# A change to a kernel

A Trainium2 kernel in raw Bass. Each change is traced through the code before it is run; then its result is given, and at the end why.

## The inputs

From the reference program:

~~~python
D_MODEL = 1024
BATCH = 1
SEQ = 512
DEPTH = 1
CHUNK = 64
N_HEADS = D_MODEL // 128
HEAD_DIM = 64
ATT_W = N_HEADS * HEAD_DIM
Q_BLOCK = 128
CONV_C = D_MODEL // 2
CONV_K = 31
PEER_HEADS = 8
PEER_DK = 128
PEER_DHALF = PEER_DK // 2
N_KEYS = 128
N_EXPERTS = N_KEYS * N_KEYS
PEER_TOPK = 16
PEER_BLOCK = 128
ALPHA = (2.0 * DEPTH) ** 0.25
BETA = (8.0 * DEPTH) ** -0.25
LN_EPS = 1e-5
SPLIT_SIZES = (ATT_W, ATT_W, ATT_W, N_HEADS, CONV_C, CONV_C, D_MODEL, D_MODEL)
IN_WIDTH = int(sum(SPLIT_SIZES))
kernel_name = "hybrid_fox_conformer_peer_block"
_drawn_inputs = setup_inputs
def setup_inputs(seed: int = 0) -> dict:
    key = jax.random.key(seed)
    ks = jax.random.split(key, 24)
    f32 = jnp.float32
    nrm = lambda k, shp: jax.random.normal(k, shp, f32)
    L, D = DEPTH, D_MODEL
    return {
        "x": nrm(ks[0], (BATCH, SEQ, D)),
        "c": nrm(ks[1], (BATCH, D)),
        "w_mod": nrm(ks[2], (L, D, 6 * D)) * (0.5 * D ** -0.5),
        "b_mod": nrm(ks[3], (L, 6 * D)) * 0.02,
        "w_in": nrm(ks[4], (L, D, IN_WIDTH)) * D ** -0.5,
        "b_f": jax.random.uniform(ks[5], (L, N_HEADS), f32, 1.0, 5.0),
        "conv_w": nrm(ks[6], (L, CONV_K, CONV_C)) * CONV_K ** -0.5,
        "conv_b": nrm(ks[7], (L, CONV_C)) * 0.02,
        "conv_ln_g": 1.0 + 0.02 * nrm(ks[8], (L, CONV_C)),
        "conv_ln_b": 0.02 * nrm(ks[9], (L, CONV_C)),
        "w_attn_out": nrm(ks[10], (L, ATT_W, D)) * (ATT_W ** -0.5 * BETA),
        "w_conv_out": nrm(ks[11], (L, CONV_C, D)) * (CONV_C ** -0.5 * BETA),
        "w_out": nrm(ks[12], (L, D, D)) * (D ** -0.5 * BETA),
        "ln1_g": 1.0 + 0.02 * nrm(ks[13], (L, D)),
        "ln1_b": 0.02 * nrm(ks[14], (L, D)),
        "peer_wq": nrm(ks[15], (L, D, PEER_HEADS * PEER_DK)) * D ** -0.5,
        "peer_sub_keys": nrm(ks[16], (L, 2, N_KEYS, PEER_DHALF)) * PEER_DHALF ** -0.5,
        "peer_u": nrm(ks[17], (L, N_EXPERTS, D)) * D ** -0.5,
        "peer_v": nrm(ks[18], (L, N_EXPERTS, D)) * BETA,
        "ln2_g": 1.0 + 0.02 * nrm(ks[19], (L, D)),
        "ln2_b": 0.02 * nrm(ks[20], (L, D)),
    }
def setup_inputs(seed=0):
    import zlib
    import numpy as np
    out = dict(_drawn_inputs(seed))
    spreads = {}
    factors = {'conv_b': 3.061, 'conv_ln_g': 3.967, 'conv_ln_b': 4.261, 'ln2_g': 2.835, 'ln2_b': 2.949}
    for name, (base, spread) in spreads.items():
        noise = np.random.default_rng([zlib.crc32(name.encode()), seed]).standard_normal(out[name].shape)
        drawn = base * np.exp(spread * noise) if base else spread * noise
        out[name] = __import__('jax').numpy.asarray(drawn.astype(out[name].dtype))
    for name, factor in factors.items():
        out[name] = (out[name] * factor).astype(out[name].dtype)
    return out
~~~

## The kernel

This version passes the check below. Parts that the changes do not touch are left out, as marked.

~~~python
from contextlib import ExitStack
import concourse.bass as bass
from concourse import mybir
F32 = mybir.dt.float32
F32R = mybir.dt.float32r
I32 = mybir.dt.int32
U32 = mybir.dt.uint32
ALU = mybir.AluOpType
ACT = mybir.ActivationFunctionType
AX = mybir.AxisListType.X
P = 128
D = 1024
T = 512
KD = D // P
TT = T // P
HEADS = 8
DH = 64
AW = HEADS * DH
AT = AW // P
CC = 512
CT = CC // P
TAPS = 31
PH = 8
NK = 128
TOPK = 16
HK = PH * TOPK
MODT = 6 * D // P
# ... lines 28 to 30 left out
HALF = D // 2
Q0, K0, F0, V0, C0, G0 = 0, 4, 8, 9, 13, 21
Y0, O0, W0, NBLK = 37, 45, 53, 61
RAW = 4
SPL = 3
STREAM = [("mod", m) for m in range(16)]
# ... lines 37 to 40 left out
AT_STREAM = {e: s for s, e in enumerate(STREAM)}
RECTS = [(0, 1, 16), (1, 1, 8), (2, 2, 5), (4, 4, 3), (8, 8, 1)]
NCAND = sum(na * nb for _, na, nb in RECTS)
CH = NK
GR = 8
LEAD = 16
# ... lines 47 to 52 stand in the diff
        KB = 1024
        base = (nc.sbuf_base + 31) // 32 * 32
        def sb(name, shape, dt, kb):
            return nc.alloc_sbuf_tensor_at(name, shape, dt, offset=base + int(kb * KB))
        def sem(name):
            return ctx.enter_context(nc.semaphore(name))
        bank = [ctx.enter_context(nc.psum_tensor(f"bank{i}", [P, 512], F32)) for i in range(8)]
# ... lines 60 to 79 left out
        gb = sb("gb", [P, KD, T], F32, 165)
        xn = sb("xn", [P, TT, D], F32, 149)
        uraw = sb("uraw", [P, KD, T], F32, 165)
        attT = sb("attT", [P, AT, T], F32, 181)
        frow = sb("frow", [HEADS, 4, T], F32, 189)
        cs = sb("cs", [P, D], F32, 197)
# ... lines 86 to 94 stand in the diff
        vraw = sb("vraw", [P, VR, HALF], F32, 168)
        vhi = sb("vhi", [P, VR, HALF], F32R, 176)
# ... lines 97 to 107 stand in the diff
        xfin = sb("xfin", [P, TT, D], F32, 72)
        rows2 = sb("rows2", [P, 3, D], F32, 88)
        cur = [201 * KB]
        def small(name, shape, dt):
            n = 4
            for s in shape[1:]:
                n *= s
            t = nc.alloc_sbuf_tensor_at(name, shape, dt, offset=base + cur[0])
            cur[0] += (n + 31) // 32 * 32
            return t
        ident = small("ident", [P, P], F32)
        iota = small("iota", [P, NK], F32)
        consts = small("consts", [P, P], F32)
        modc = small("modc", [P, MODT], F32)
        bmod = small("bmod", [P, MODT], F32)
        convw = small("convw", [P, CT, TAPS], F32)
        convv = small("convv", [P, 3, CT], F32)
        bf = small("bf", [HEADS, 1], F32)
        stats = small("stats", [P, TT, 2, 6], F32)
# ... lines 127 to 157 stand in the diff
        c_in = sem("c_in")
        raw_in = [sem(f"raw_in{i}") for i in range(RAW)]
        raw_free = sem("raw_free")
        blk_hi = sem("blk_hi")
        blk_lo = sem("blk_lo")
        blk_mm = sem("blk_mm")
        dch = sem("dch")
        ach = sem("ach")
        pch = sem("pch")
        const_r = sem("const_r")
# ... lines 168 to 217 left out
        sc_mm = sem("sc_mm")
        sc_read = sem("sc_read")
        gate_sub = sem("gate_sub")
        gate_exp = sem("gate_exp")
# ... lines 222 to 233 stand in the diff
        u_mm = sem("u_mm")
        gel_r = sem("gel_r")
        w_mul = sem("w_mul")
# ... lines 237 to 248 left out
        alone = sem("alone")
        class Chain:
            def __init__(self, eng, s):
                self.eng, self.s, self.n, self.turn = eng, s, 0, 0
            def link(self, ins):
                self.n += 1
                ins.then_inc(self.s, 1)
                self.eng.wait_ge(self.s, self.turn + self.n)
                if not isinstance(self.turn, int):
                    self.eng.sem_inc(alone, 1)
        def need(eng, s, value):
            if not isinstance(value, int) or value > 0:
                eng.wait_ge(s, value)
# ... lines 262 to 277 left out
        NG = CH // GR
        block = ctx.enter_context(nc.Block())
        @block.sync
        def _(sp):
            sp.dma_start(xres[:], x_pt).then_inc(x_in, 16)
            sp.dma_start(cs[:], cb.broadcast_to([P, D])).then_inc(c_in, 16)
            for dst, src in ((bmod[:], b_modc), (bf[:], b_fc), (convw[:], conv_wc), (convv[:], conv_vec)):
                sp.dma_start(dst, src).then_inc(small_in, 16)
            def stream(s):
                kind, n = STREAM[s]
                if s >= RAW:
                    sp.wait_ge(raw_free, s - RAW + 1)
                sp.dma_start(raw[:, s % RAW, :], w_modt[n] if kind == "mod" else wblk[n]).then_inc(raw_in[s % RAW], 16)
# ... lines 291 to 293 left out
            sp.wait_ge(f_ready, 1)
            for h in range(HEADS):
                sp.dma_start(qa[DH:DH + 1, h, :], frow[h:h + 1, 0, :]).then_inc(aug_in, 16)
                sp.dma_start(ka[DH + 1:DH + 2, h, :], frow[h:h + 1, 1, :]).then_inc(aug_in, 16)
            for s in range(s_f, s_y):
                stream(s)
            sp.wait_ge(o_mm, HEADS)
            sp.dma_start(xres[:], x_pt).then_inc(x_again, 16)
            for i in range(2):
                sp.dma_start(rows1[:, 1 + i, :], rows[i:i + 1].broadcast_to([P, D])).then_inc(row_in, 16)
            for s in range(s_y, len(STREAM)):
                stream(s)
            sp.wait_ge(const_r, 2)
# ... lines 307 to 309 left out
            def load_u(c, slot):
                need(sp, u_lo, c - RAW + 1)
                src = u_t[c] if isinstance(c, int) else u_t[bass.ds(c, 1)].rearrange("o p d -> (o p) d")
                sp.dma_start(raw[:, slot, :], src).then_inc(u_in[slot], 16)
            def load_v(g, k, half):
                n, c = half * GR + k, GR * g + k
                need(sp, v_lo, 16 * g + n - VR + 1)
                src = v_half[c, half] if isinstance(c, int) else \
# ... lines 318 to 327 stand in the diff
                        if with_u:
                            load_u(GR * g + LEAD + k, k % RAW)
# ... lines 330 to 341 stand in the diff
                sp.dma_start(rows2[:, 1 + i, :], rows[2 + i:3 + i].broadcast_to([P, D])).then_inc(fin_in, 16)
            for t in range(TT):
                sp.wait_ge(y_r, t + 1)
                sp.dma_start(out[t * P:(t + 1) * P, :], xfin[:, t, :]).then_inc(y_out, 16)
            sp.wait_ge(y_out, 16 * TT)
        @block.gpsimd
        def _(pool):
            ch = Chain(pool, pch)
# ... lines 350 to 355 left out
            nc.gpsimd.memset(hc[:, :, 0:TAPS - 1], 0.0).then_inc(const_r, 1)
# ... lines 357 to 364 left out
            ch.link(nc.gpsimd.tensor_scalar(conv[:, i, :], hc[:, i, 0:T], convw[:, i, 0:1], convv[:, 0, i:i + 1],
                                            ALU.mult, ALU.add))
            for k in range(1, TAPS):
# ... lines 368 to 401 stand in the diff
        def _(act):
            ch = Chain(act, ach)
            def hi(n):
                s = AT_STREAM[("w", n)]
                act.wait_ge(raw_in[s % RAW], 16 * (s // RAW + 1))
                need(act, blk_mm, n - SPL + 1)
                nc.scalar.activation(whi[:, n % SPL, :], raw[:, s % RAW, :], ACT.Copy).then_inc(blk_hi, 1)
# ... lines 409 to 411 left out
            def act_parts(first):
                for kd in range(KD):
                    act.wait_ge(u_raw, first + kd + 1)
                    nc.scalar.activation(act_hi[:, kd, :], uraw[:, kd, :], ACT.Copy).then_inc(a_hi, 1)
# ... lines 416 to 421 left out
            for n in range(G0):
                hi(n + 2)
                if n < F0:
                    act.wait_ge(blk_mm, n + 1)
                    dst = qa if n < K0 else ka
                    for r in range(2):
                        ins = nc.scalar.activation(dst[0:DH, 2 * (n % 4) + r, :],
                                                   bank[z_bank[n]][r * DH:(r + 1) * DH, :], ACT.Copy,
                                                   scale=DH ** -0.5 if n < K0 else 1.0)
                    ins.then_inc(z_act, 1)
# ... lines 432 to 440 left out
                elif n >= C0 and (n - C0) % 2 == 1:
                    i = (n - C0) // 2
                    act.wait_ge(blk_mm, n + 1)
# ... lines 444 to 506 left out
            for n in range(W0, NBLK):
                if n + 2 < NBLK:
                    hi(n + 2)
                act.wait_ge(blk_mm, n + 1)
                nc.scalar.activation(qT[:, n - W0, :], bank[(n - W0) % 2][:, :], ACT.Copy).then_inc(z_act, 1)
            def part_u(c, slot):
# ... lines 513 to 547 stand in the diff
            def part_v(g, n):
                act.wait_ge(v_in[n % VR], 16 * (4 * g + n // VR + 1))
                need(act, v_mm, 16 * g + n - VR + 1)
                nc.scalar.activation(vhi[:, n % VR, :], vraw[:, n % VR, :], ACT.Copy).then_inc(v_hi, 1)
            def group(g, par, with_u, last):
                for k in range(GR):
                    cu = GR * g + LEAD + k
                    if with_u:
                        part_u(cu, k)
                    if k == 0:
                        part_w(GR * g + GR - 1, GR - 1)
                    part_v(g, k)
                    if with_u and k:
                        gelu(cu - 1, par * GR + k - 1)
                part_v(g, 8)
                part_v(g, 9)
                if with_u:
                    gelu(GR * g + LEAD + GR - 1, par * GR + GR - 1)
                part_v(g, 10)
                for k in range(GR):
                    if k + 11 < 16:
                        part_v(g, k + 11)
                    if k and not last:
# ... lines 571 to 579 stand in the diff
            group(NG - 1, 1, False, True)
            root(4)
        @block.vector
        def _(dve):
            ch = Chain(dve, dch)
# ... lines 585 to 589 left out
            def entry():
                s = done[0]
                kind, n = STREAM[s]
                dve.wait_ge(raw_in[s % RAW], 16 * (s // RAW + 1))
                if kind == "mod":
                    nc.vector.scalar_tensor_tensor(out=raw[:, s % RAW, :], in0=raw[:, s % RAW, :], scalar=1.0,
                                                   in1=cs[:], op0=ALU.mult, op1=ALU.mult,
                                                   accum_out=modc[:, n:n + 1]).then_inc(raw_free, 1)
                else:
                    dve.wait_ge(blk_hi, n + 1)
                    nc.vector.tensor_tensor(wlo[:, n % SPL, :], raw[:, s % RAW, :],
                                            whi[:, n % SPL, :].bitcast(F32), ALU.subtract).then_inc(raw_free, 1)
                done[0] += 1
            def norm(src, dst, roots):
# ... lines 604 to 610 left out
                nc.vector.tensor_scalar(sq[:, 0, :], mv[:, :, 1], EPS, None, ALU.add).then_inc(var_r, 1)
# ... lines 612 to 621 left out
            def modulate(sh, sc, first):
                for kd in range(KD):
                    dve.wait_ge(xT_mm, first + kd + 1)
                    nc.vector.tensor_scalar(uraw[:, kd, :], bank[kd][:, :], modc[:, sc + kd:sc + kd + 1],
                                            modc[:, sh + kd:sh + kd + 1], ALU.mult, ALU.add).then_inc(u_raw, 1)
# ... lines 627 to 738 left out
            for n in range(Y0, O0):
                until(n + 2)
                if (n - Y0) % 2 == 1:
# ... lines 742 to 753 left out
                    for r in range(2):
                        m = 2 * j + r
                        dve.wait_ge(a_hi, KD + m + 1)
# ... lines 757 to 798 left out
            modulate(24, 32, KD)
            until(NBLK - 1)
            def low_u(c, slot):
# ... lines 802 to 818 stand in the diff
                for o, w, i in zip(top, spare, idx):
# ... lines 820 to 833 stand in the diff
                    off = 0
                    for a, na, nb in RECTS:
                        shape = [P, PH, na, nb]
                        last = nc.vector.tensor_tensor(
                            dst[:, :, off:off + na * nb].rearrange("p h (a b) -> p h a b", b=nb),
                            src[:, :, 0, a:a + na].unsqueeze(3).broadcast_to(shape),
# ... lines 840 to 914 stand in the diff
                nc.vector.tensor_tensor(el[:, k, :], wf[:, k % 2, :], eh[:, k, :].bitcast(F32),
                                        ALU.subtract).then_inc(w_lo, 1)
            def low_v(g, n):
# ... lines 918 to 920 left out
            def add(g, half, first):
                for t in range(TT):
                    dve.wait_ge(pv_mm, 8 * g + 4 * half + t + 1)
                    need(dve, pv_add, 8 * g + 4 * half + t - 7)
                    dst = acc[:, t, half * HALF:(half + 1) * HALF]
                    if first:
                        nc.vector.tensor_copy(dst, bank[2 + t][:, :]).then_inc(pv_add, 1)
                    else:
                        nc.vector.tensor_tensor(dst, dst, bank[2 + t][:, :], ALU.add).then_inc(pv_add, 1)
            def group(g, par, with_u, first, last, last_row=False):
                for k in range(GR):
                    if with_u:
                        low_u(GR * g + LEAD + k, k)
                    if k == 0:
                        weigh(g, GR - 1, par * GR + GR - 1)
                        low_w(g, GR - 1)
                    low_v(g, k)
                    if k == 0 and first is not True:
                        add(g - 1, 1, first == "second")
                if last:
                    dve.wait_ge(w_mul, CH)
                    diagonals(dg2, 40)
                for n in range(8, 11):
                    low_v(g, n)
                add(g, 0, first is True)
                if last:
                    gate_row(rows2[:, 0, :], 0, 2)
                for k in range(GR):
                    if k + 11 < 16:
                        low_v(g, k + 11)
                    if k and not last:
# ... lines 952 to 964 stand in the diff
            group(NG - 1, 1, False, False, True)
            add(NG - 1, 1, False)
            dve.wait_ge(fin_in, 48)
            dve.wait_ge(g_row, 2)
            dve.wait_ge(pv_add, 8 * NG)
# ... lines 970 to 980 left out
            for t in range(TT):
                nc.vector.tensor_tensor(xfin[:, t, :], acc[:, t, :], rows2[:, 2, :], ALU.add).then_inc(y_r, 1)
        @block.tensor
        def _(pe):
            mm = nc.tensor.matmul
# ... lines 986 to 989 left out
            def transposes(turn):
                pe.wait_ge(xn_r, turn)
# ... lines 992 to 996 left out
            def low_ready(n):
                pe.wait_ge(raw_free, AT_STREAM[("w", n)] + 1)
            def tile(n, o):
# ... lines 1000 to 1004 left out
                last.then_inc(blk_mm, 1)
            def rows_block(n, b, o0):
                low_ready(n)
                for kk in range(2):
                    kd = 2 * b + kk
# ... lines 1010 to 1080 left out
            for n in range(Y0, O0):
# ... lines 1082 to 1091 left out
                last.then_inc(blk_mm, 1)
                pe.wait_ge(blk_mm, n + 1)
# ... lines 1094 to 1103 left out
            pe.wait_ge(a_lo, 2 * KD)
            for half in range(2):
                for b in range(4):
                    rows_block(O0 + 4 * half + b, b, 4 * half)
                pe.wait_ge(blk_mm, O0 + 4 * half + 4)
                pe.nop().then_inc(o1_mm, 1)
            transposes(2)
            pe.wait_ge(a_lo, 3 * KD)
            for h in range(PH):
                need(pe, z_act, len(by_act) + h - 1 if h > 1 else 0)
# ... lines 1114 to 1158 stand in the diff
                pe.wait_ge(w_lo, GR * g + k + 1)
                for t in range(TT):
                    if k == 0:
                        need(pe, pv_add, 8 * g + 4 * half + t - 3)
# ... lines 1163 to 1171 left out
            def group(g, with_u, last=False):
                for k in range(GR):
                    if with_u:
                        first_product(GR * g + LEAD + k, k)
                    second_product(g, k, 0)
                if last:
# ... lines 1178 to 1186 stand in the diff
            group(NG - 1, False, True)
def kernel(**inputs):
    import numpy as np
    import concourse.bacc as _bacc
# ... lines 1191 to 1200 left out
    gates = cbc + CC
# ... lines 1202 to 1232 left out
~~~

## The check

Each version is built for the chip and then run in the instruction-level simulator with its race detector on. The run must end, and the outputs must be finite and agree with the reference within bounds. A version can fail by a data race, a semaphore race, a deadlock, NaN or inf, wrong values, a read of memory that it has not written, or a refusal by the build. The simulator fills memory that was never written with NaN and refuses most reads of bytes that still belong to an earlier tile.

## Change 1, to the kernel above

~~~diff
--- before.py
+++ after.py
@@ -47,6 +47,11 @@
 TB = 64
 NTB = T // TB
 TOK = 4
+NBT = P // TOK
+OH = 4
+PRE_T, PRE_G = 8, 4
+PRE = TT * (PRE_T + PRE_G)
+PS = 12
 VR = 4
 def build(nc, x, cb, b_modc, w_modt, wblk, b_fc, conv_wc, conv_vec, keys_t, u_t, v_tab, rows, out):
     with ExitStack() as ctx:
@@ -86,9 +91,11 @@
         ptmp = sb("ptmp", [P, T], F32, 189)
         rbc = sb("rbc", [P, 4, T], F32, 189)
         qT = sb("qT", [P, PH, T], F32, 72)
+        gelz = sb("gelz", [P, PS, T], F32, 88)
         gel = sb("gel", [P, LEAD, T], F32, 88)
+        gback = sb("gback", [P, 4, 2, T], F32, 72)
         stage = sb("stage", [P, 2, NK, TB], F32, 120)
-        eq = sb("eq", [P, 2 * TOPK, NCAND], F32, 120)
+        eq = sb("eq", [P, 2, TOPK, NCAND], F32, 192)
         acc = sb("acc", [P, TT, D], F32, 120)
         eh = sb("eh", [P, GR, T], F32R, 136)
         el = sb("el", [P, GR, T], F32R, 152)
@@ -97,11 +104,9 @@
         vlo = sb("vlo", [P, VR, HALF], F32R, 184)
         gring = sb("gring", [P, 2, NTB, 2, TB], F32, 192)
         wf = sb("wf", [P, 2, T], F32, 56)
-        sc2 = sb("sc2", [P, 2 * PH, NK], F32, 184)
-        oneJ = sb("oneJ", [P, 2, TOK, NK], F32, 184)
-        oneI = sb("oneI", [P, 2, TOK, NK], F32, 188)
-        selT = sb("selT", [P, 3, T], F32, 192)
-        selI = sb("selI", [P, 2, T], I32, 68)
+        sc2 = sb("sc2", [P, 2 * PH, NK], F32, 112)
+        one = [sb(f"one{i}", [P, 2, TOK, NK], F32, kb) for i, kb in enumerate((184, 188, 112, 116))]
+        selT = sb("selT", [P, 3, P], F32, 199)
         outg = sb("outg", [P, TT, D], F32, 149)
         dg1 = sb("dg1", [P, KD, P], F32, 189)
         dg2 = sb("dg2", [P, KD, P], F32, 100)
@@ -127,31 +132,23 @@
         mv = small("mv", [P, TT, 2], F32)
         sq = small("sq", [P, 4, TT], F32)
         att_s = small("att_s", [P, 4, TT], F32)
-        jsel = small("jsel", [P, TOK], F32)
         assert cur[0] <= nc.sbuf_usable_end - base, cur[0]
         mask = sb("mask", [P, T], F32, 85.5)
-        keys = sb("keys", [P, 2 * NK], F32, 200)
-        tk = [120 + 7]
-        def scratch(name, shape, dt):
-            n = 4
-            for s in shape[1:]:
-                n *= s
-            t = sb(name, shape, dt, tk[0])
-            tk[0] += (n + 1023) // 1024
-            return t
-        sv = scratch("sv", [P, PH, 2, TOPK], F32)
-        si = scratch("si", [P, PH, 2, TOPK], U32)
-        sif = scratch("sif", [P, PH, 2, TOPK], F32)
-        cand = scratch("cand", [P, PH, NCAND], F32)
-        cand2 = scratch("cand2", [P, PH, NCAND], F32)
-        ecand = scratch("ecand", [P, PH, NCAND], F32)
-        cv = scratch("cv", [P, PH, TOPK], F32)
-        pos = scratch("pos", [P, PH, TOPK], U32)
-        posf = scratch("posf", [P, PH, TOPK], F32)
-        sel = scratch("sel", [P, 2, PH, TOPK], F32)
-        gsum = scratch("gsum", [P, 2, PH], F32)
-        assert tk[0] <= 168
+        keys = sb("keys", [P, 2 * NK], F32, 56)
+        sv = sb("sv", [P, PH, 2, TOPK], F32, 57)
+        si = sb("si", [P, PH, 2, TOPK], U32, 58)
+        sif = sb("sif", [P, PH, 2, TOPK], F32, 59)
+        cv = sb("cv", [P, PH, TOPK], F32, 68)
+        pos = sb("pos", [P, PH, TOPK], U32, 68.5)
+        posf = sb("posf", [P, PH, TOPK], F32, 69)
+        sel = sb("sel", [P, 2, PH, TOPK], F32, 69.5)
+        gsum = sb("gsum", [P, 2, PH], F32, 70.5)
+        selI = sb("selI", [P, 2, P], I32, 71)
+        cand = sb("cand", [P, PH, NCAND], F32, 184)
+        cand2 = sb("cand2", [P, PH, NCAND], F32, 186)
+        ecand = sb("ecand", [P, PH, NCAND], F32, 188)
         gates_dram = nc.dram_tensor("gates_by_key", [NTB, P, NK, TB], F32, kind="Internal").ap()
+        gel_dram = nc.dram_tensor("gelu_ahead", [PRE // 4, P, 4, T], F32, kind="Internal").ap()
         x1_dram = nc.dram_tensor("x_after_first", [TT, P, D], F32, kind="Internal").ap()
         small_in = sem("small_in")
         x_in = sem("x_in")
@@ -222,12 +219,15 @@
         sel_r = sem("sel_r")
         selT_mm = sem("selT_mm")
         selT_sb = sem("selT_sb")
-        sel_all = sem("sel_all")
-        oneJ_r = sem("oneJ_r")
-        oneI_r = sem("oneI_r")
+        eq_r = sem("eq_r")
+        eqm_r = sem("eqm_r")
+        one_r = sem("one_r")
+        onem_r = sem("onem_r")
         gt_mm = sem("gt_mm")
         gt_sb = sem("gt_sb")
         stage_out = [sem(f"stage_out{i}") for i in range(2)]
+        gel_out = sem("gel_out")
+        back_in = [sem(f"back_in{i}") for i in range(4)]
         u_in = [sem(f"u_in{i}") for i in range(RAW)]
         u_hi = sem("u_hi")
         u_lo = sem("u_lo")
@@ -318,10 +318,27 @@
                     v_half[bass.ds(c, 1), half].rearrange("o e d -> (o e) d")
                 sp.dma_start(vraw[:, n % VR, :], src).then_inc(v_in[n % VR], 16)
             sp.wait_ge(raw_free, len(STREAM))
-            for c in range(LEAD):
+            def store_gel(m, slot):
+                sp.wait_ge(gel_out, 16 * m + 16)
+                sp.wait_ge(gel_r, 4 * m + 4)
+                dst = gel_dram[m] if isinstance(m, int) else \
+                    gel_dram[bass.ds(m, 1)].rearrange("o p c t -> (o p) c t")
+                sp.dma_start(dst, gelz[:, 4 * slot:4 * slot + 4, :]).then_inc(gel_out, 16)
+            sp.sem_inc(gel_out, 16)
+            for c in range(PRE_T):
                 load_u(c, c % RAW)
+            store_gel(0, 0)
+            with sp.Fori(0, TT - 1) as it:
+                for i in range(PS // 4):
+                    for j in range(4):
+                        load_u(12 * it + (PRE_T + 4 * i + j), j)
+                    store_gel(3 * it + (1 + i), (1 + i) % 3)
+            for c in range(PRE - 4, PRE):
+                load_u(c, c % RAW)
+            for m in range(PRE // 4 - 2, PRE // 4):
+                store_gel(m, m % 3)
             for i in range(2):
-                sp.wait_ge(stage_out[i], 16 * NTB // 2)
+                sp.wait_ge(stage_out[i], 16 * (NTB // 2 + 1))
             def pair(it, with_u):
                 for g in (2 * it, 2 * it + 1):
                     for k in range(GR):
@@ -330,12 +347,12 @@
                         load_v(g, k, 0)
                     for k in range(GR):
                         load_v(g, k, 1)
-            pair(0, True)
-            with sp.Fori(1, NG // 2 - 1) as it:
+            for it in range(PRE // GR // 2):
+                pair(it, GR * 2 * it + LEAD >= PRE)
+            with sp.Fori(PRE // GR // 2, NG // 2 - 1) as it:
                 pair(it, True)
             pair(NG // 2 - 1, False)
             sp.wait_ge(w_mul, CH)
-            sp.wait_ge(sc_mm, TT)
             sp.wait_ge(x1_out, 16)
             sp.dma_start(xfin[:], x1_dram.rearrange("t p d -> p t d")).then_inc(fin_in, 16)
             for i in range(2):
@@ -368,34 +385,41 @@
                 ch.link(nc.gpsimd.tensor_scalar(ptmp[:], hc[:, i, k:k + T], convw[:, i, k:k + 1], None, ALU.mult))
                 ch.link(nc.gpsimd.tensor_tensor(conv[:, i, :], conv[:, i, :], ptmp[:], ALU.add))
             pool.nop().then_inc(conv_p, 1)
-            pool.wait_ge(raw_free, AT_STREAM[("mod", MODT - 1)] + 1)
-            nc.gpsimd.memset(keys[:], 0.0).then_inc(const_r, 1)
             pool.wait_ge(x1_r, TT)
             pool.dma_start(x1_dram.rearrange("t p d -> p t d"), xres[:]).then_inc(x1_out, 16)
-            pool.wait_ge(sel_all, 1)
-            def one_hot(n, b):
-                need(pool, oneJ_r, n)
-                nc.gpsimd.tensor_copy(jsel[:], selT[:, 1, bass.ds(n * TOK, TOK)]).then_inc(pch, 1)
-                pool.wait_ge(pch, ch.n + n + 1)
-                need(pool, gt_mm, n - 1)
-                pool.sem_inc(alone, 1)
-                for j in range(TOK):
-                    ins = nc.gpsimd.tensor_scalar(oneJ[:, b, j, :], iota[:], jsel[:, j:j + 1], None, ALU.is_equal)
-                ins.then_inc(oneJ_r, 1)
-            one_hot(0, 0)
-            one_hot(1, 1)
-            with pool.Fori(1, T // TOK // 2) as it:
-                one_hot(2 * it, 0)
-                one_hot(2 * it + 1, 1)
+            pool.wait_ge(blk_mm, NBLK)
+            nc.gpsimd.memset(keys[:], 0.0).then_inc(const_r, 1)
+            def by_expert(t):
+                for h in range(PH):
+                    pool.wait_ge(eq_r, 8 * t + (h + 1))
+                    nc.gpsimd.tensor_tensor(eq[:, h % 2], eq[:, h % 2],
+                                            ecand[:, h, :].unsqueeze(1).broadcast_to([P, TOPK, NCAND]),
+                                            ALU.mult).then_inc(eqm_r, 1)
+            def by_gate(t):
+                for b in range(NBT):
+                    pool.wait_ge(one_r, NBT * t + (b + 1))
+                    row = one[b % OH][:, 1]
+                    nc.gpsimd.tensor_tensor(row, row,
+                                            selT[:, 2, b * TOK:(b + 1) * TOK].unsqueeze(2).broadcast_to([P, TOK, NK]),
+                                            ALU.mult).then_inc(onem_r, 1)
+            by_expert(0)
+            with pool.Fori(0, TT - 1) as it:
+                by_expert(it + 1)
+                by_gate(it)
+            by_gate(TT - 1)
             for i in range(2):
-                pool.wait_ge(stage_out[i], 16 * NTB // 2)
+                pool.wait_ge(stage_out[i], 16 * (NTB // 2 + 1))
             def load_g(pr, slot):
                 need(pool, w_mul, 2 * pr - 2)
                 src = gates_dram[:, :, bass.ds(2 * pr, 2), :].rearrange("b p i t -> p b i t")
                 pool.dma_start(gring[:, slot], src).then_inc(g_in[slot], 16)
-            load_g(0, 0)
-            load_g(1, 1)
-            with pool.Fori(1, CH // 4) as it:
+            for pr in range(PRE // 2):
+                load_g(pr, pr % 2)
+                if pr == 0:
+                    pool.wait_ge(gel_out, 16 * (PRE // 4 + 1))
+                pool.dma_start(gback[:, pr % 4], gel_dram[pr // 2, :, 2 * (pr % 2):2 * (pr % 2) + 2, :]
+                               ).then_inc(back_in[pr % 4], 16)
+            with pool.Fori(PRE // 4, CH // 4) as it:
                 load_g(2 * it, 0)
                 load_g(2 * it + 1, 1)
         @block.scalar
@@ -513,35 +537,56 @@
                 act.wait_ge(u_in[slot % RAW], 16 * (c // RAW + 1) if isinstance(c, int) else 4 * c + 16 - 4 * (slot % RAW))
                 need(act, u_mm, c - 1)
                 nc.scalar.activation(whi[:, slot % 2, :], raw[:, slot % RAW, :], ACT.Copy).then_inc(u_hi, 1)
-            def gelu(c, slot):
+            def gelu(c, slot, buf=gel):
                 act.wait_ge(u_mm, c + 1)
-                need(act, w_mul, c - LEAD + 1)
-                nc.scalar.activation(gel[:, slot, :], bank[slot % 2][:, :], ACT.Gelu_apprx_tanh).then_inc(gel_r, 1)
-            for t in range(TT):
-                for j in range(4):
-                    c = 4 * t + j
-                    part_u(c, c)
-                    if c:
-                        gelu(c - 1, c - 1)
-                act.wait_ge(gate_sub, t + 1)
-                nc.scalar.activation(sel[:, 1, :, :], cv[:], ACT.Exp).then_inc(gate_exp, 1)
-            gelu(LEAD - 1, LEAD - 1)
-            def gates(n, b, s, t0):
-                act.wait_ge(gt_mm, n + 1)
-                dst = stage[:, s, :, bass.ds(t0, TOK)].rearrange("p i t -> p t i")
-                nc.scalar.activation(dst, bank[2 + b][:, :].rearrange("p (t i) -> p t i", t=TOK),
+                if buf is gel:
+                    act.wait_ge(w_mul, c - LEAD + 1)
+                nc.scalar.activation(buf[:, slot, :], bank[slot % 2][:, :], ACT.Gelu_apprx_tanh).then_inc(gel_r, 1)
+            def ahead(c, p, last=False):
+                if not isinstance(c, int) or c:
+                    if (p - 1) % 4 == 0:
+                        act.wait_ge(gel_out, 4 * (c - 1 - (p - 1) % 4) - 16 if not isinstance(c, int)
+                                    else max(16, 4 * (c - 1) - 16))
+                    gelu(c - 1, (p - 1) % PS, gelz)
+                if not last:
+                    part_u(c + 1, (p + 1) % PS)
+            def gates(t, b):
+                s, t0 = b // (TB // TOK), b % (TB // TOK) * TOK
+                if t0 == 0:
+                    act.wait_ge(stage_out[s], 16 * t + 16)
+                act.wait_ge(gt_mm, NBT * t + (b + 1 + OH))
+                nc.scalar.activation(stage[:, s, :, t0:t0 + TOK].rearrange("p i t -> p t i"),
+                                     bank[2 + b % 2][:, :].rearrange("p (t i) -> p t i", t=TOK),
                                      ACT.Copy).then_inc(gt_sb, 1)
-            per = TB // TOK
-            for tb in range(NTB):
-                s = tb % 2
-                need(act, stage_out[s], 16 * (tb // 2))
-                with act.Fori(0, per // 2) as it:
-                    for b in range(2):
-                        gates(2 * it + (tb * per + b), b, s, it * 2 * TOK + b * TOK)
-                act.wait_ge(gt_sb, (tb + 1) * per)
-                act.dma_start(gates_dram[tb], stage[:, s]).then_inc(stage_out[s], 16)
+                if t0 == TB - TOK:
+                    act.wait_ge(gt_sb, NBT * t + (b + 1 + 2))
+                    dst = gates_dram[2 * t + s] if isinstance(t, int) else \
+                        gates_dram[bass.ds(2 * t + s, 1)].rearrange("o p i t -> (o p) i t")
+                    act.dma_start(dst, stage[:, s]).then_inc(stage_out[s], 16)
+            def selecting(t, c0, p0):
+                for j in range(PRE_T):
+                    ahead(c0 + j, p0 + j)
+                    if j == 5:
+                        act.wait_ge(gate_sub, t + 1)
+                        nc.scalar.activation(sel[:, 1, :, :], cv[:], ACT.Exp).then_inc(gate_exp, 1)
+            def laying(t, c0, p0, last):
+                for b in range(NBT):
+                    if b % 8 == 1:
+                        ahead(c0 + b // 8, p0 + b // 8, last and b > NBT - 8)
+                    gates(t, b)
+            act.sem_inc(gt_sb, 2)
             for i in range(2):
-                act.wait_ge(stage_out[i], 16 * NTB // 2)
+                act.sem_inc(stage_out[i], 16)
+            part_u(0, 0)
+            selecting(0, 0, 0)
+            with act.Fori(0, TT - 1) as it:
+                selecting(it + 1, 12 * it + PRE_T, PRE_T)
+                laying(it, 12 * it + 2 * PRE_T, 2 * PRE_T, False)
+            laying(TT - 1, PRE - PRE_G, PRE - PRE_G, True)
+            act.wait_ge(gel_out, 16 * (PRE // 4))
+            gelu(PRE - 1, (PRE - 1) % PS, gelz)
+            for i in range(2):
+                act.wait_ge(stage_out[i], 16 * (NTB // 2 + 1))
             def part_w(c, k):
                 act.wait_ge(w_mul, c + 1)
                 nc.scalar.activation(eh[:, k, :], wf[:, k % 2, :], ACT.Copy).then_inc(w_hi, 1)
@@ -571,9 +616,9 @@
                         part_w(GR * g + GR + k - 1, k - 1)
             for k in range(GR - 1):
                 part_w(k, k)
-            group(0, 0, True, False)
-            group(1, 1, True, False)
-            with act.Fori(1, NG // 2 - 1) as it:
+            for g in range(PRE // GR):
+                group(g, g % 2, GR * g + LEAD >= PRE, False)
+            with act.Fori(PRE // GR // 2, NG // 2 - 1) as it:
                 group(2 * it, 0, True, False)
                 group(2 * it + 1, 1, True, False)
             group(NG - 2, 0, False, False)
@@ -802,17 +847,20 @@
                 dve.wait_ge(u_hi, c + 1)
                 nc.vector.tensor_tensor(wlo[:, slot % 2, :], raw[:, slot % RAW, :],
                                         whi[:, slot % 2, :].bitcast(F32), ALU.subtract).then_inc(u_lo, 1)
-            def rest(lists, wide, top, idx, spare, free=None):
+            def best(lists, top, idx, spare, between, free=None):
                 for o, v in zip(top, lists):
                     last = nc.vector.max(o[:, 0:8], v)
                 link(last)
+                between()
                 for o, v, i in zip(top, lists, idx):
                     nc.vector.max_index(i[:, 0:8], o[:, 0:8], v)
+                between()
                 for o, v, w in zip(top, lists, spare):
                     last = nc.vector.match_replace(w, o[:, 0:8], v, NEG)
                 link(last)
                 if free is not None:
                     nc.vector.nop().then_inc(free, 1)
+                between()
                 for o, w in zip(top, spare):
                     last = nc.vector.max(o[:, 8:16], w)
                 link(last)
@@ -820,14 +868,20 @@
                     last = nc.vector.max_index(i[:, 8:16], o[:, 8:16], w)
                 link(last)
             both = [(h, s) for h in range(PH) for s in range(2)]
-            def select(t):
+            heads = range(PH)
+            def select(t, c0, p0):
+                split = [0]
+                def ahead():
+                    if split[0] < PRE_T:
+                        split[0] += 1
+                        low_u(c0 + split[0], (p0 + split[0]) % PS)
+                ahead()
                 dve.wait_ge(sc_mm, t + 1)
                 dve.sem_inc(alone, 1)
-                rest([bank[4 + h // 2][:, (h % 2) * 256 + s * NK:(h % 2) * 256 + (s + 1) * NK] for h, s in both], NK,
+                best([bank[4 + h // 2][:, (h % 2) * 256 + s * NK:(h % 2) * 256 + (s + 1) * NK] for h, s in both],
                      [sv[:, h, s, :] for h, s in both], [si[:, h, s, :] for h, s in both],
-                     [sc2[:, 2 * h + s, :] for h, s in both], sc_read)
-                low_u(4 * t, 0)
-                low_u(4 * t + 1, 1)
+                     [sc2[:, 2 * h + s, :] for h, s in both], ahead, sc_read)
+                ahead()
                 link(nc.vector.tensor_copy(sif[:], si[:]))
                 link(nc.vector.tensor_scalar(sif[:, :, 0, :], sif[:, :, 0, :], float(NK), None, ALU.mult))
                 for src, dst in ((sv, cand), (sif, ecand)):
@@ -840,75 +894,84 @@
                             src[:, :, 1, 0:nb].unsqueeze(2).broadcast_to(shape), ALU.add)
                         off += na * nb
                 link(last)
-                heads = range(PH)
-                rest([cand[:, h, :] for h in heads], NCAND, [cv[:, h, :] for h in heads],
-                     [pos[:, h, :] for h in heads], [cand2[:, h, :] for h in heads])
+                best([cand[:, h, :] for h in heads], [cv[:, h, :] for h in heads],
+                     [pos[:, h, :] for h in heads], [cand2[:, h, :] for h in heads], lambda: None)
+                ahead()
                 nc.vector.tensor_copy(posf[:], pos[:])
                 link(nc.vector.tensor_copy(gsum[:, 1, :], cv[:, :, 0]))
                 nc.vector.tensor_tensor(cv[:], cv[:], gsum[:, 1, :].unsqueeze(2).broadcast_to([P, PH, TOPK]),
                                         ALU.subtract).then_inc(gate_sub, 1)
-                low_u(4 * t + 2, 2)
-                low_u(4 * t + 3, 3)
-                for h in range(0, PH, 2):
-                    shape = [P, 2, TOPK, NCAND]
-                    e3 = eq[:]
-                    for r in range(2):
-                        last = nc.vector.tensor_tensor(
-                            e3[:, r * TOPK:(r + 1) * TOPK, :],
-                            posf[:, h + r, :].unsqueeze(2).broadcast_to([P, TOPK, NCAND]),
-                            iota[:, 0:NCAND].unsqueeze(1).broadcast_to([P, TOPK, NCAND]), ALU.is_equal)
-                    link(last)
-                    for r in range(2):
-                        last = nc.vector.tensor_tensor(
-                            e3[:, r * TOPK:(r + 1) * TOPK, :], e3[:, r * TOPK:(r + 1) * TOPK, :],
-                            ecand[:, h + r, :].unsqueeze(1).broadcast_to([P, TOPK, NCAND]), ALU.mult)
-                    link(last)
-                    link(nc.vector.tensor_reduce(sel[:, 0, h:h + 2, :].rearrange("p h k -> p (h k)"), e3, AX, ALU.add))
+                def compare(h):
+                    shape = [P, TOPK, NCAND]
+                    nc.vector.tensor_tensor(eq[:, h % 2], posf[:, h, :].unsqueeze(2).broadcast_to(shape),
+                                            iota[:, 0:NCAND].unsqueeze(1).broadcast_to(shape),
+                                            ALU.is_equal).then_inc(eq_r, 1)
+                compare(0)
+                compare(1)
+                for h in heads:
+                    if h % 4 == 1:
+                        ahead()
+                    dve.wait_ge(eqm_r, 8 * t + (h + 1))
+                    link(nc.vector.tensor_reduce(sel[:, 0, h, :], eq[:, h % 2], AX, ALU.add))
+                    if h + 2 < PH:
+                        compare(h + 2)
                 dve.wait_ge(gate_exp, t + 1)
                 link(nc.vector.tensor_reduce(gsum[:, 0, :], sel[:, 1, :, :], AX, ALU.add))
                 link(nc.vector.reciprocal(gsum[:, 1, :], gsum[:, 0, :]))
                 nc.vector.tensor_tensor(sel[:, 1, :, :], sel[:, 1, :, :],
                                         gsum[:, 1, :].unsqueeze(2).broadcast_to([P, PH, TOPK]),
                                         ALU.mult).then_inc(sel_r, 1)
+                while split[0] < PRE_T:
+                    ahead()
+            def transposed(t):
                 dve.wait_ge(selT_mm, t + 1)
-                nc.vector.tensor_copy(selT[:, 0, bass.ds(t * P, P)], bank[2][:, 0:P])
-                link(nc.vector.tensor_copy(selT[:, 2, bass.ds(t * P, P)], bank[2][:, P:2 * P]))
+                nc.vector.tensor_copy(selT[:, 2, :], bank[2][:, P:2 * P])
+                link(nc.vector.tensor_copy(selI[:, 0, :], bank[2][:, 0:P]))
+                link(nc.vector.tensor_scalar(selI[:, 1, :], selI[:, 0, :], NK - 1, None, ALU.bitwise_and))
+                link(nc.vector.tensor_scalar(selI[:, 0, :], selI[:, 0, :], NK.bit_length() - 1, None,
+                                             ALU.logical_shift_right))
+                link(nc.vector.tensor_copy(selT[:, 0:2, :], selI[:]))
                 nc.vector.nop().then_inc(selT_sb, 1)
+            def one_hots(t, c0, p0, last):
+                for b in range(NBT):
+                    if b % 8 == 1 and not (last and b > NBT - 8):
+                        low_u(c0 + (b // 8 + 1), (p0 + b // 8 + 1) % PS)
+                    dve.wait_ge(gt_mm, NBT * t + (b + 1))
+                    row = one[b % OH]
+                    shape = [P, TOK, NK]
+                    for r in range(2):
+                        ins = nc.vector.tensor_tensor(
+                            row[:, r], iota[:].unsqueeze(1).broadcast_to(shape),
+                            selT[:, 1 - r, b * TOK:(b + 1) * TOK].unsqueeze(2).broadcast_to(shape), ALU.is_equal)
+                    ins.then_inc(one_r, 1)
+            low_u(0, 0)
             n0 = ch.n
-            select(0)
-            per_tile = ch.n - n0
-            with dve.Fori(1, TT) as it:
-                ch.turn, ch.n = (it - 1) * per_tile, ch.n
-                select(it)
+            select(0, 0, 0)
+            transposed(0)
+            per = ch.n - n0
+            with dve.Fori(0, TT - 1) as it:
+                ch.turn = it * per
+                select(it + 1, 12 * it + PRE_T, PRE_T)
+                one_hots(it, 12 * it + 2 * PRE_T, 2 * PRE_T, False)
+                dve.wait_ge(onem_r, NBT * it + NBT)
+                transposed(it + 1)
             ch.turn = 0
-            ch.n = n0 + TT * per_tile
-            link(nc.vector.tensor_copy(selI[:, 0, :], selT[:, 0, :]))
-            link(nc.vector.tensor_scalar(selI[:, 1, :], selI[:, 0, :], NK - 1, None, ALU.bitwise_and))
-            link(nc.vector.tensor_scalar(selI[:, 0, :], selI[:, 0, :], NK.bit_length() - 1, None,
-                                         ALU.logical_shift_right))
-            nc.vector.tensor_copy(selT[:, 0, :], selI[:, 0, :])
-            nc.vector.tensor_copy(selT[:, 1, :], selI[:, 1, :]).then_inc(sel_all, 1)
-            dve.wait_ge(sel_all, 1)
-            def one_hot(n, b):
-                need(dve, gt_mm, n - 1)
-                for j in range(TOK):
-                    last = nc.vector.tensor_scalar(oneI[:, b, j, :], iota[:], selT[:, 0, bass.ds(n * TOK + j, 1)],
-                                                   selT[:, 2, bass.ds(n * TOK + j, 1)], ALU.is_equal, ALU.mult)
-                last.then_inc(oneI_r, 1)
-            one_hot(0, 0)
-            one_hot(1, 1)
-            with dve.Fori(1, T // TOK // 2) as it:
-                one_hot(2 * it, 0)
-                one_hot(2 * it + 1, 1)
+            ch.n = n0 + TT * per
+            one_hots(TT - 1, PRE - PRE_G, PRE - PRE_G, True)
             def weigh(g, k, slot):
                 c = GR * g + k
-                dve.wait_ge(gel_r, c + 1)
+                if isinstance(c, int) and c < PRE:
+                    dve.wait_ge(back_in[c // 2 % 4], 16 * (c // 8 + 1))
+                    src = gback[:, c // 2 % 4, c % 2, :]
+                else:
+                    dve.wait_ge(gel_r, c + 1)
+                    src = gel[:, slot, :]
                 s = (k // 2) % 2
                 dve.wait_ge(g_in[s], 16 * (2 * g + k // 4 + 1))
                 need(dve, v_mm, 16 * g + k - 7)
                 need(dve, w_lo, c - 1)
                 nc.vector.tensor_tensor(wf[:, k % 2, :].rearrange("p (b t) -> p b t", t=TB),
-                                        gel[:, slot, :].rearrange("p (b t) -> p b t", t=TB),
+                                        src.rearrange("p (b t) -> p b t", t=TB),
                                         gring[:, s, :, k % 2, :], ALU.mult).then_inc(w_mul, 1)
             def low_w(g, k):
                 dve.wait_ge(w_hi, GR * g + k + 1)
@@ -952,13 +1015,13 @@
                         weigh(g + 1, k - 1, (1 - par) * GR + k - 1)
                         low_w(g + 1, k - 1)
             for i in range(2):
-                dve.wait_ge(stage_out[i], 16 * NTB // 2)
+                dve.wait_ge(stage_out[i], 16 * (NTB // 2 + 1))
             for k in range(GR - 1):
                 weigh(0, k, k)
                 low_w(0, k)
-            group(0, 0, True, True, False)
-            group(1, 1, True, "second", False)
-            with dve.Fori(1, NG // 2 - 1) as it:
+            for g in range(PRE // GR):
+                group(g, g % 2, GR * g + LEAD >= PRE, (True, "second", False)[min(g, 2)], False)
+            with dve.Fori(PRE // GR // 2, NG // 2 - 1) as it:
                 group(2 * it, 0, True, False, False)
                 group(2 * it + 1, 1, True, False, False)
             group(NG - 2, 0, False, False, False)
@@ -1114,45 +1177,61 @@
                 tile(W0 + h, bank[h % 2][:, :])
             pe.wait_ge(small_in, 96)
             pe.wait_ge(z_act, len(by_act) + PH)
-            def first_product(c, slot):
-                pe.wait_ge(u_lo, c + 1)
-                need(pe, gel_r, c - 1)
-                for kd in range(KD):
+            def first_product(c, slot, kds=range(KD)):
+                if kds[0] == 0:
+                    pe.wait_ge(u_lo, c + 1)
+                    need(pe, gel_r, c - 1)
+                for kd in kds:
                     w = slice(kd * P, (kd + 1) * P)
                     last = three(bank[slot % 2][:, :], whi[:, slot % 2, w], wlo[:, slot % 2, w],
                                  act_hi[:, kd, :], act_lo[:, kd, :], kd == 0, kd == KD - 1)
-                last.then_inc(u_mm, 1)
-            def sel_T(t):
-                pe.wait_ge(sel_r, t + 1)
-                need(pe, selT_sb, t)
-                for r in range(2):
-                    last = nc.tensor.transpose(bank[2][:, r * P:(r + 1) * P],
-                                               sel[:, r, :, :].rearrange("p h k -> p (h k)"), ident[:])
-                last.then_inc(selT_mm, 1)
-            for t in range(TT):
+                if kds[-1] == KD - 1:
+                    last.then_inc(u_mm, 1)
+            def retrieval_scores(t):
                 need(pe, sc_read, t)
                 for h in range(PH):
                     last = mm(bank[4 + h // 2][:, (h % 2) * 256:(h % 2 + 1) * 256], qT[:, h, t * P:(t + 1) * P],
                               keys[:], start=True, stop=True)
                 last.then_inc(sc_mm, 1)
-                for j in range(4):
-                    first_product(4 * t + j, 4 * t + j)
-                sel_T(t)
-            pe.wait_ge(selT_sb, TT)
-            def token_gates(n, b):
-                pe.wait_ge(oneJ_r, n + 1)
-                pe.wait_ge(oneI_r, n + 1)
-                need(pe, gt_sb, n - 1)
+            def sel_T(t):
+                pe.wait_ge(sel_r, t + 1)
+                pe.wait_ge(gt_sb, NBT * t + 2)
+                for r in range(2):
+                    last = nc.tensor.transpose(bank[2][:, r * P:(r + 1) * P],
+                                               sel[:, r, :, :].rearrange("p h k -> p (h k)"), ident[:])
+                last.then_inc(selT_mm, 1)
+            def token_gates(t, b):
+                n = NBT * t + b
+                pe.wait_ge(onem_r, n + 1)
+                pe.wait_ge(gt_sb, n + 1)
+                if b == 0:
+                    pe.wait_ge(selT_sb, t + 1)
+                row = one[b % OH]
                 for j in range(TOK):
-                    last = mm(bank[2 + b][:, j * NK:(j + 1) * NK], oneJ[:, b, j, :], oneI[:, b, j, :],
+                    last = mm(bank[2 + b % 2][:, j * NK:(j + 1) * NK], row[:, 0, j, :], row[:, 1, j, :],
                               start=True, stop=True)
                 last.then_inc(gt_mm, 1)
-            token_gates(0, 0)
-            token_gates(1, 1)
-            with pe.Fori(1, T // TOK // 2) as it:
-                token_gates(2 * it, 0)
-                token_gates(2 * it + 1, 1)
-            pe.wait_ge(gt_sb, T // TOK)
+            def selecting(t, c0, p0):
+                for j in range(PRE_T):
+                    first_product(c0 + j, (p0 + j) % PS)
+                    if j == PRE_T // 2 - 1 and t + 1 < TT:
+                        retrieval_scores(t + 1)
+            def laying(t, c0, p0):
+                for b in range(NBT):
+                    token_gates(t, b)
+                    if b % 2 == 1:
+                        first_product(c0 + b // 8, (p0 + b // 8) % PS, range(b % 8 - 1, b % 8 + 1))
+            pe.sem_inc(gt_mm, OH)
+            retrieval_scores(0)
+            selecting(0, 0, 0)
+            sel_T(0)
+            for t in range(TT - 1):
+                c0 = PRE_T + (PRE_T + PRE_G) * t
+                selecting(t + 1, c0, c0)
+                laying(t, c0 + PRE_T, c0 + PRE_T)
+                sel_T(t + 1)
+            laying(TT - 1, PRE - PRE_G, PRE - PRE_G)
+            pe.wait_ge(gt_sb, T // TOK + 2)
             def second_product(g, k, half):
                 n = half * GR + k
                 pe.wait_ge(v_lo, 16 * g + n + 1)
@@ -1178,9 +1257,9 @@
                     gate_row(dg2, 0, 2)
                 for k in range(GR):
                     second_product(g, k, 1)
-            group(0, True)
-            group(1, True)
-            with pe.Fori(1, NG // 2 - 1) as it:
+            for g in range(PRE // GR):
+                group(g, GR * g + LEAD >= PRE)
+            with pe.Fori(PRE // GR // 2, NG // 2 - 1) as it:
                 group(2 * it, True)
                 group(2 * it + 1, True)
             group(NG - 2, False)
~~~

### Trace

1. Hunks in order.
- Constants: NBT=32, OH=4, PRE=48, PS=12.
- Buffers: gelz 88–112 KiB, gback 72–88, eq at 192, sc2 112–120, four `one` buffers (184, 188, 112, 116), selT 199, keys 56, sv/si/sif 57–60, cv to selI 68–72, cand/cand2/ecand 184/186/188; gel_dram.
- Semaphores: eq_r, eqm_r, one_r, onem_r, gel_out, back_in; sel_all, oneJ_r, oneI_r go.
- sp: u loads, `store_gel`, `pair`; `sc_mm` wait removed.
- pool: keys memset moved, `by_expert`, `by_gate`, gback loads.
- act: `ahead`, `gates`, `selecting`, `laying`.
- dve: `best`, `select`, `transposed`, `one_hots`, `weigh`.
- pe: split `first_product`, `sel_T`, `token_gates`.

2. Space. NCAND = 16+8+10+12+8 = 54. eq takes 2·16·54·4 = 6912 B, so 192–198.75; selT takes 1.5 KiB, 199–200.5; small tensors start at 201. Each cand is 1728 B in a 2 KiB step. keys, sv, si, sif are 1 KiB each and end at 60. The 68–72 group: cv 68–68.5, pos to 69, posf to 69.5, sel to 70.5, gsum, selI 71–72. None of these sums crosses. The declarations of raw, whi and wlo are left out; the old wf at 56–60 and selI at 68–72 lived beside u slots 0 and 1, so both ranges were already usable then. The keys memset now waits `blk_mm, NBLK`, after every w block is read.

3. Do cand and sc2 clash with the one-hot buffers? one0/one1 cover cand to ecand and one2/one3 cover sc2. DVE order per trip is `select(it+1)`, `one_hots(it)`, `transposed(it+1)`. Pool's last ecand read of tile it+1 is closed by `dve.wait_ge(eqm_r, 8 * t + (h + 1))` at h=7, before one_hots. In the other direction, the next select writes after `dve.wait_ge(selT_mm, t + 1)`; PE issues that transpose after `laying(it)`, and the Trainium skill's TensorE page says matmuls complete in program order. Both directions close.

4. One-hot ring. gt_mm starts at 4. DVE for n waits n+1, meaning product n−4 is done, which is the reader of `one[b % 4]`. Pool waits one_r n+1 and multiplies half 1; PE waits onem_r n+1, which covers both halves. n=0: 1≤4. n=4: 5, product 0. n=127: 128, product 123. gt_sb starts at 2; PE waits n+1, so gate copy n−2 has left bank 2+b%2. ACT waits gt_mm n+5, product n. Half 0 takes selT row 1 (J), half 1 takes row 0 (I) times the gate, the old lhsT and rhs roles.

5. Bank 2 is shared by transposes and gates. `sel_T(t)` waits gt_sb 32t+2, all of the previous tile's copies. PE gate b=0 waits selT_sb t+1, so DVE has read the transposes. selT itself is overwritten after `dve.wait_ge(onem_r, NBT * it + NBT)`, Pool's last read. `transposed` links the int copy, and, shift and final copy; selT row 2, copied first, completes before those links on the FIFO engine.

6. eq: compare(0), compare(1); the reduce of h waits eqm_r, is linked, then compare(h+2) rewrites eq[h%2]. Pool reads after eq_r 8t+h+1. Tile 0, h=7 needs 8; tile 3, h=7 needs 32. Pool's order by_expert(it+1), by_gate(it) matches DVE's.

7. Chain counts: select(0)+transposed(0) give `per` links. In trip it the turn is it·per and n starts at n0+per, so the first wait is n0+(it+1)·per+1. After three trips the total is n0+4·per, as set. No link sits in one_hots.

8. Chunk indices. DVE: low_u 0, then 1–8 in select(0); trip it: 12it+9…16 in select, 12it+17…20 in one_hots; after it=2 the last is 44, then 45, 46, 47, with b=25 skipped. ACT's part_u covers the same chunks, gelu lags by one, and gelu(47) is explicit. PE: 0–7, then 8 and 4 per trip, then 44–47. p and c agree modulo 12, so raw slot, whi slot and bank parity agree. `4*c+16-4*(slot%RAW)` for c=9, slot 1 gives 48 = 16·(2+1). `act.wait_ge(u_mm, c-1)` keeps the whi/wlo slot of c−2 safe.

9. Does select deadlock? Six low_u calls precede gate_sub, up to c0+6. ACT's j=5 `ahead` performs part_u(c0+6) before waiting gate_sub. The seventh needs part_u(c0+7), after Exp, whose gate_sub is already given. PE waits sc_read t+1 after chunk c0+3; DVE gives it after low_u(c0+3). These close.

10. Does laying deadlock? PE does kd 0,1 at b=1 and kd 6,7 at b=7, raising u_mm. ACT at b=9 needs that u_mm for gelu(c0); PE b=7 needs copies through b=5 only. PE at b=9 starts c0+1, whose low_u was done at DVE b=1. For chunk 47, b=25 needs low_u at b=17. The split accumulation stays in bank 0/1 while gates use 2/3, so a `start` there clears no open group: the skill's PSUM page makes that clear per bank.

11. gelz stores. gel_out starts at 16; `store_gel(m)` waits 16m+16 and gel_r 4m+4. Stores are 0, then 1–9 in three trips, then 10, 11. gelu of chunk 4m waits 16m−16, so store m−3 is finished: chunk 12 waits 32, store 0; chunk 44 waits 160, store 8. Loads run to 4m+7 before store m, beyond the chunk 4m+5 that ACT needs. Final value 16+12·16 = 208, exactly pool's `16 * (PRE // 4 + 1)`. The wait of 192 before gelu(47) is met by store 10.

12. Is an engine increment on a DMA semaphore a fault? The skill's DMA page says the semaphore must be 0 at first DMA use. `sp.sem_inc(gel_out, 16)` and ACT's increments of stage_out break that wording. The increments precede every DMA on the same issuing stream, are multiples of 16, and each later DMA waits for the former value, so no wait can be met by a mixture. Whether the check enforces a zero start is not printed; a residual risk. stage_out ends at 16+4·16 = 80, the value waited.

13. gback. Load pr waits w_mul 2pr−2, later than slot pr−4's readers need. weigh waits back_in[c//2%4] at 16(c//8+1): c=0 gives 16, c=47 gives slot 3 at 96, six loads. Overlap with qT: pool's gel_out 208 implies all 48 products and so the scores, whose PE instructions come earlier. xfin comes after w_mul CH, also covering the removed sc_mm wait.

14. Switch to gel. with_u begins at g=4: 32+16=48, in all engines. gelu(48) writes bytes that gelz held after w_mul 33, which follows back_in and gel_out 208. weigh(6,0,·) uses c=48, slot 0, written with par 0. Loops resume at Fori(3,7); pool has 24 unrolled pairs, then from 12·2.

15. gring, vlo, eh and acc overlay selection buffers; each writer first waits both stage_out at 80, after ACT's last copies and PE's last gates. xres's place and some x1_out waits are left out, so sc2's new early write at 112 cannot be compared with the x1 DMA. The old gel also covered 112–120 in this phase, but its slots 12–15 were written at a later chunk.

16. Weighing: no certain fault was found. The riskiest access is DVE rewriting sc2 and cand over the `one` buffers that PE reads, closed by `dve.wait_ge(selT_mm, t + 1)`. The remaining doubts are the seeded DMA semaphores and the unseen xres placement. The forecast is that the version passes.

Verdict before the run: it passes the check (chance of passing: 80 in 100).

### Result

The version passed the check.

## Why change 1 passed

A near version failed with a data race:

~~~text
RaceCondition: Single-core race (core 0)
WRITE(keys_115) without proper synchronization with prior op READ(whi_52) which is PE instruction #1398, but this WRITE is only synchronized with PE instructions through #1386.
Prior Instruction I-8896 :  PE Matmult out=[dt.float32@bank7_set:[[512, 128], [1, 512]]] in=[dt.float32r@whi_52_set+2048:[[3072, 128], [1, 512]], dt.float32r@act_lo_50_set+1408:[[4096, 128], [1, 128]]] start_tensor_calc=False stop_tensor_calc=False tile_size=(128, 128) tile_position=(0, 0) 
Current Instruction I-1453 :  PL Memset wait:S[raw_free]>=101 out=[dt.float32@keys_115_set:[[256, 128], [1, 256]]] mode=Const constant=0  update:S[const_r]++1
~~~

From that version to this one:

~~~diff
--- before.py
+++ after.py
@@ -386,8 +386,8 @@
                 ch.link(nc.gpsimd.tensor_tensor(conv[:, i, :], conv[:, i, :], ptmp[:], ALU.add))
             pool.nop().then_inc(conv_p, 1)
-            pool.wait_ge(raw_free, AT_STREAM[("mod", MODT - 1)] + 1)
-            nc.gpsimd.memset(keys[:], 0.0).then_inc(const_r, 1)
             pool.wait_ge(x1_r, TT)
             pool.dma_start(x1_dram.rearrange("t p d -> p t d"), xres[:]).then_inc(x1_out, 16)
+            pool.wait_ge(blk_mm, NBLK)
+            nc.gpsimd.memset(keys[:], 0.0).then_inc(const_r, 1)
             def by_expert(t):
                 for h in range(PH):
@@ -877,5 +877,4 @@
                         low_u(c0 + split[0], (p0 + split[0]) % PS)
                 ahead()
-                need(dve, gt_mm, NBT * t - (NBT - OH) if isinstance(t, int) and t == 0 else NBT * t - (NBT - OH))
                 dve.wait_ge(sc_mm, t + 1)
                 dve.sem_inc(alone, 1)
~~~

The fragile access is Pool's zeroing of `keys`, which the change moves to 56 KiB. The message shows that this range overlaps the bytes of `whi` at element offset 2048. With `n % SPL` and `SPL` = 3, that is slot 2 of the projection weights. The u chunks use only `slot % 2`, so nothing reuses slot 2 afterwards.

The line that keeps the memset safe is `pool.wait_ge(blk_mm, NBLK)`. Each block's last matmul increments `blk_mm`, NBLK is 61, and the Trainium skill's TensorE page states that matmuls complete in program order. The value 61 therefore means that every read of slot 2 is over.

The near version waited only for `raw_free` at `AT_STREAM[("mod", MODT - 1)] + 1`, printed as 101. That count says the DVE has consumed stream entries, not that PE has read `whi`. The checker found I-1453 ordered only through PE instruction #1386, while I-8896, PE instruction #1398, still read `whi` and wrote `bank7`.

In the kernel before the change the same early wait was enough, because `keys` stood at 200 KiB, away from `whi` and on the end of `cs`, whose last reader is the last `mod` entry, which itself raises `raw_free` to 101. The deciding rule comes from the code and the message: an overlay whose first writer runs on another engine than the last reader of its bytes needs a wait that covers that reader. The other differing hunk removes a `gt_mm` wait and is not what the message names.

On a chip. No chip run of this version is shown, and a pass in the simulator leaves that open.

The trace in hindsight. The forecast was right. Step 2 decided the keys risk: it placed `keys` at 56 KiB and named the wait on `blk_mm, NBLK`, though the layout of `whi` was left out and the closing step ranked another access riskiest. Step 3's closing through `selT_mm` also recounts correctly and covers the removed `gt_mm` wait.

One number is false, in step 11: "chunk 4m+5 that ACT needs". `gelu(4m+3)` stands before `part_u(4m+5)` in `ahead`, so only chunk 4m+4 must be loaded; the closing holds.

The result settles, for the simulator only, the seeded `gel_out` and `stage_out` of step 12 and the early write of `sc2` at 112 KiB in step 15, which rested on left-out lines.

To carry over. When a buffer is moved onto another's bytes, check that its first writer, including an early memset on an otherwise idle engine, waits for the last reader of those bytes and not merely for a count of consumed inputs that another instruction raises.
